# A change to a kernel

A Trainium2 kernel in Tile. Each change is traced through the code before it is run; then its result is given, and at the end why.

## The inputs

From the reference program:

~~~python
D_MODEL = 1024
BATCH = 1
SEQ = 512
DEPTH = 1
FOX_HEADS = 8
FOX_HEAD_DIM = 64
FOX_WIDTH = FOX_HEADS * FOX_HEAD_DIM
DIFF_HEADS = 4
DIFF_QK_DIM = 64
DIFF_V_DIM = 2 * DIFF_QK_DIM
DIFF_WIDTH = DIFF_HEADS * DIFF_V_DIM
BRANCH_WIDTH = 512
N_BRANCHES = 2
BLOCK_Q = 128
ROPE_THETA = 10000.0
NORM_EPS = 1e-6
SUBLN_EPS = 1e-5
SPLIT_SIZES = [
    FOX_WIDTH,
    FOX_WIDTH,
    FOX_WIDTH,
    FOX_HEADS,
    FOX_WIDTH,
    DIFF_HEADS * 2 * DIFF_QK_DIM,
    DIFF_HEADS * 2 * DIFF_QK_DIM,
    DIFF_WIDTH,
    DIFF_WIDTH,
    N_BRANCHES * D_MODEL,
]
N_IN = sum(SPLIT_SIZES)
SPLIT_POINTS = [int(v) for v in np.cumsum(SPLIT_SIZES)[:-1]]
MEM_LEN = 256
A_HEADS = 8
A_HEAD_DIM = 64
A_WIDTH = A_HEADS * A_HEAD_DIM
MOBA_BLOCK = 256
MOBA_TOPK = 3
Q_BLOCK = 128
G_HEADS = 4
G_WIDTH = D_MODEL - A_WIDTH
G_HEAD_V = G_WIDTH // G_HEADS
G_KEY_WIDTH = G_WIDTH // 2
G_HEAD_K = G_KEY_WIDTH // G_HEADS
G_GATE_RANK = 16
G_GATE_NORM = 16.0
G_CHUNK = 64
X_HEADS = 4
def setup_inputs(seed=0):
    out = dict(first_inputs(seed))
    for name, value in second_inputs(seed + 1).items():
        if name != "x":
            out[name + "_2"] = value
    return out
def setup_inputs(seed=0):
    import zlib
    import numpy as np
    out = dict(_drawn_inputs(seed))
    spreads = {}
    factors = {'b_gate_2': 3.925,
     'g_norm_2': 4.151,
     'norm_xattn_2': 8.0,
     'norm_mem_2': 8.0,
     'norm_mlp_2': 6.568}
    for name, (base, spread) in spreads.items():
        noise = np.random.default_rng([zlib.crc32(name.encode()), seed]).standard_normal(out[name].shape)
        drawn = base * np.exp(spread * noise) if base else spread * noise
        out[name] = __import__('jax').numpy.asarray(drawn.astype(out[name].dtype))
    for name, factor in factors.items():
        out[name] = (out[name] * factor).astype(out[name].dtype)
    return out
~~~

## The kernel

This version passes the check below. Parts that the changes do not touch are left out, as marked.

~~~python
import math
from contextlib import ExitStack
import numpy as np
import concourse.bass as bass
import concourse.tile as tile
from concourse import mybir
from concourse._compat import with_exitstack
from concourse.masks import make_identity
F32 = mybir.dt.float32
F32R = mybir.dt.float32r
U8 = mybir.dt.uint8
AF = mybir.ActivationFunctionType
# ... lines 13 to 15 left out
P = 128
T = 512
D = 1024
NT = T // P
# ... lines 20 to 24 left out
class Event:
    def __init__(self):
        self.at = None
class Weave:
    def __init__(self, tc):
        self.tc, self.nc = tc, tc.nc
        self.now, self.last = 0.0, None
        self.streams = []
# ... lines 33 to 39 left out
    def mm(self, o, lhsT, rhs, start, stop):
        self.nc.tensor.matmul(o, lhsT, rhs, start=start, stop=stop)
        n, m = o.free_size(), o.partition_size()
        if rhs.dtype == F32R:
            self._chain(max(n * 0.4219, 107 if m > 64 else 53))
        else:
            self._chain(4 * max(n * 0.4219, 53))
    def mm3(self, o, lh, ll, rh, rl, start, stop):
        self.mm(o, lh, rh, start, False)
        self.mm(o, lh, rl, False, False)
        self.mm(o, ll, rh, False, stop)
    def transpose(self, o, i, ident):
        self.nc.tensor.transpose(o, i, ident)
        self._chain(109)
    def add(self, gen, first=False):
        item = [gen, 0.0, None]
        self.streams.insert(0, item) if first else self.streams.append(item)
    def run(self):
        while self.streams:
            soonest = None
            for item in list(self.streams):
                gen, at, ev = item
                if ev is not None:
                    if ev.at is None:
                        continue
                    at = ev.at
                if at <= self.now:
                    try:
                        y = next(gen)
                        item[1], item[2] = (0.0, y) if isinstance(y, Event) else (self.now + (y or 0.0), None)
                    except StopIteration:
                        self.streams.remove(item)
                    break
# ... lines 73 to 78 stand in the diff
def two_block_kernel(ctx: ExitStack, tc: tile.TileContext, a: dict, out: bass.AP):
    nc = tc.nc
    x_in = a["x"][0]
    w_in, w_branch, w_out = a["w_in"][0], a["w_branch"][0], a["w_out"][0]
    w_in2, w_out2 = a["w_in_2"][0], a["w_out_2"][0]
    w_xq, w_xkv, w_xo = a["w_xq_2"][0], a["w_xkv_2"][0], a["w_xo_2"][0]
    w_up, w_down = a["w_up_2"][0], a["w_down_2"][0]
    const = ctx.enter_context(tc.tile_pool(name="const", bufs=1))
    wts = ctx.enter_context(tc.tile_pool(name="wts", bufs=4))
    big = ctx.enter_context(tc.tile_pool(name="big", bufs=1))
    small = ctx.enter_context(tc.tile_pool(name="small", bufs=8))
    dram = ctx.enter_context(tc.tile_pool(name="dram", bufs=1, space=DRAM))
    ps_acc = ctx.enter_context(tc.tile_pool(name="ps_acc", bufs=4, space=PSUM))
    ps = ctx.enter_context(ExitStack())
    ps_att = ps.enter_context(tc.tile_pool(name="ps_att", bufs=1, space=PSUM))
    pe = Weave(tc)
    def acc_bank():
        return ps_acc.tile([P, 512], F32, tag="acc", name="acc")
# ... lines 97 to 99 left out
        return ps_att.tile([P, 512], F32, tag="tp", name="tp")
    def av_bank():
        return ps_att.tile([P, 512], F32, tag="av", name="av")
    ident = const.tile([P, P], F32, name="ident")
# ... lines 104 to 113 left out
    def ev(name):
        return events.setdefault(name, Event())
    def done(name, after=0.0):
        ev(name).at = pe.now + after
    def split(h, l, src, scale=None):
        hf = h.bitcast(F32)
        if scale is None:
            nc.scalar.copy(h, src)
            nc.vector.tensor_tensor(l, src, hf, op=ALU.subtract)
        else:
            nc.scalar.activation(h, src, AF.Copy, scale=scale)
            nc.vector.scalar_tensor_tensor(l, src, scale, hf, op0=ALU.mult, op1=ALU.subtract)
    def pair(pool, shape, tag, bufs=1):
        h = pool.tile(shape, F32R, tag=tag + "_h", name=tag + "_h", bufs=bufs)
        l = pool.tile(shape, F32R, tag=tag + "_l", name=tag + "_l", bufs=bufs)
        return h, l
    queue, loaded = [], []
    AHEAD = 2
# ... lines 132 to 138 stand in the diff
        split(wh, wl, raw)
        loaded.append(tuple(z.rearrange("p (k c) -> p k c", c=c) for z in (wh, wl)))
    def ahead(n):
        while len(loaded) < n and queue:
# ... lines 143 to 146 left out
    class ProjT:
        def __init__(self, srcT, src, evac, need=(), name=None, lat=None, n=T, bank=None, parts=None):
            self.srcT, self.evac, self.need, self.name, self.lat, self.n = srcT, evac, need, name, lat or LATP, n
            self.kts = src.shape[0] // P
            cw = 1024 // self.kts
            self.blocks = [src[:, c:c + cw] for c in range(0, src.shape[1], cw)]
            self.cw, self.bank = cw, bank
            queue.extend(self.blocks)
        def part(self, acc, w, c, lo, hi):
            (xh, xl), (wh, wl) = self.srcT, w
            for k in range(self.kts):
                pe.mm3(acc[:, lo:hi], wh[:, k, c], wl[:, k, c], xh[:, k, lo:hi], xl[:, k, lo:hi],
                       k == 0, k == self.kts - 1)
                yield 0
        def run(self):
            for e in self.need:
                yield ev(e)
            m = 0
            for _ in self.blocks:
                w = next_w()
                for j in range(self.cw // P):
                    acc = (self.bank or acc_bank)()
                    yield from self.part(acc, w, slice(j * P, j * P + P), 0, self.n)
                    self.evac(m, acc[:, :self.n])
                    if self.name:
                        done(self.name if len(self.blocks) * self.cw == P else f"{self.name}{m}", self.lat)
                    m += 1
    class LateT:
        def __init__(self, jobs, first, last):
            self.jobs, self.first, self.last = jobs, first, last
# ... lines 177 to 191 left out
    class ProjN:
        def __init__(self, srcT, src, evac, need=(), tiles=None, name=None, nt=NT, depth=2, cut=0, knead=None,
                     kts=None, lat=2500.0):
            self.srcT, self.evac, self.need, self.tiles = srcT, evac, need, tiles
            self.name, self.nt, self.lat, self.cut, self.knead = name, nt, lat, cut, knead or {}
            self.n = src.shape[0] // (2 * P)
            self.flat = self.n - depth
            self.kts = kts or range(0, 2 * self.n, 2)
            queue.extend(src[k * P:(k + 2) * P, :] for k in self.kts)
# ... lines 201 to 242 left out
    class Do:
        def __init__(self, f):
            self.run = f
    def stream(jobs):
        for j in jobs:
            yield from j.run()
# ... lines 249 to 262 left out
    def gain(pool, ap, bufs=2):
# ... lines 264 to 266 left out
    def norm_t(pool, src, g, dst, t, name, lat, gap=1700.0, parts=None):
        xn = pool.tile([P, D], F32, tag="xn", name="xn", bufs=2)
        rs = rstd_of(parts or [sumsq(src, xn)])
        for c in (slice(0, 512), slice(512, D)):
            nc.vector.scalar_tensor_tensor(xn[:, c], src[:, c], rs, g[:, c], op0=ALU.mult, op1=ALU.mult)
        yield lat
        for k0 in range(0, 8, 4):
            tp = tp_bank()
            for k in range(4):
                pe.transpose(tp[:, k * P:k * P + P], xn[:, (k0 + k) * P:(k0 + k + 1) * P], ident)
            s = slice(t * P, t * P + P)
            split(dst[0][:, k0:k0 + 4, s], dst[1][:, k0:k0 + 4, s], tp.rearrange("p (k s) -> p k s", s=P))
            yield gap
        done(f"{name}{t}", 700.0)
# ... lines 281 to 294 stand in the diff
            return self.pool.tile([P, T], F32, tag=tag, name=tag, bufs=bufs)
        def gate(self, z):
            th = self.wk("th")
            nc.scalar.activation(th, z, AF.Tanh, scale=0.5)
            zg = self.pool.tile([P, T], F32, tag="zg", name="zg", bufs=self.zg_bufs)
            nc.vector.scalar_tensor_tensor(zg, th, 1.0, z, op0=ALU.add, op1=ALU.mult)
            return zg
        def probs(self, s, n, window):
            p = self.wk("p")
            m = small.tile([P, 1], F32, tag="m", name="m")
            nc.vector.tensor_tensor_reduce(out=p[:, :n], in0=s[:, :n], in1=window, scale=1.0, scalar=HUGE,
                                           op0=ALU.add, op1=ALU.min, accum_out=m)
            sm = small.tile([P, 1], F32, tag="sm", name="sm")
            nc.scalar.activation(p[:, :n], p[:, :n], AF.Exp, bias=m, scale=-1.0, accum_out=sm)
# ... lines 309 to 319 stand in the diff
            qs = slice(i * P, i * P + P)
            if extra is not None:
                pe.mm(s[:, :n], extra[0], extra[1][:, :n], True, False)
            pe.mm(s[:, :n], q[0][part, qs], k[0][part, :n], extra is None, False)
# ... lines 324 to 351 stand in the diff
        def log_sigmoid(self, zs, shape):
            nas = [self.wk("na")[:shape[0], :shape[1]] for _ in zs]
            for z, na in zip(zs, nas):
# ... lines 355 to 359 left out
                nc.vector.scalar_tensor_tensor(z, z, 0.0, na, op0=ALU.min, op1=ALU.subtract)
        def head_norms(self, os, gsc, zgs, dst, k0, eps, name):
            lns = []
# ... lines 363 to 369 stand in the diff
                pe.mm(ms, ones, sh, True, False)
                pe.mm(ms, ones, sl, False, True)
                ln = self.wk("ln")
                nc.scalar.activation(ln, ms, AF.Ln, bias=eps)
                lns.append(ln)
            for h, (o, ln, zg) in enumerate(zip(os, lns, zgs)):
# ... lines 376 to 378 left out
                split(dst[0][:, k0 + h, :], dst[1][:, k0 + h, :], o)
            done(name, 7000.0)
        def qk_evac(self, store, tag, scale):
            def f(n, acc):
                t = (self.qk(tag + "_h"), self.qk(tag + "_l"))
# ... lines 384 to 392 stand in the diff
                if nxt > i and any(ev(e).at is None or ev(e).at > pe.now for e in w["need"]):
                    break
                for e in w["need"]:
                    yield ev(e)
                with tc.high_priority():
# ... lines 398 to 433 stand in the diff
    mixT = pair(big, [P, 8, T], "mixT")
    def cols(base, t, n=1):
        return w_in[:, base + P * t:base + P * (t + n)]
    def cols2(base, t, n=1):
        return w_in2[:, base + P * t:base + P * (t + n)]
# ... lines 439 to 450 stand in the diff
            xt = n1.tile([P, D], F32, tag="xt", name="xt", bufs=4)
            nc.sync.dma_start(xt, x_in[t * P:t * P + P, :])
            xts.append(xt)
            if t == 0:
                g = gain(n1, a["g_pre"])
# ... lines 456 to 464 stand in the diff
        att = Att(a1, 8, 4)
        wf = a1.tile([P, 8, 8], F32, name="wf")
        nc.scalar.dma_start(wf, w_in[:, 1536:1544].rearrange("(k p) c -> p k c", p=P))
        wfh, wfl = pair(a1, [P, 8, 8], "wfs")
        split(wfh, wfl, wf)
        bf = a1.tile([8, 1], F32, name="bf")
        nc.scalar.dma_start(bf, a["b_forget"].rearrange("o h -> h o"))
        selr = a1.tile([P, 8], F32, name="selr")
        nc.scalar.dma_start(selr, a["c_sel"])
        sel = a1.tile([P, 8], F32R, name="sel")
        nc.vector.tensor_copy(sel, selr)
        crow = a1.tile([P, T], F32R, name="crow")
        nc.vector.memset(crow.bitcast(F32), 0.0)
        def forget():
            fs = sc_bank()
            for k in range(8):
                pe.mm3(fs[:8, :], wfh[:, k, :], wfl[:, k, :], hT[0][:, k, :], hT[1][:, k, :], k == 0, k == 7)
                yield 0
            cs = att.wk("cs")[:8, :]
            nc.vector.tensor_scalar(cs, fs[:8, :], bf, None, op0=ALU.add)
# ... lines 485 to 516 left out
        def rope_evac(store, tag, scale):
            def f(n, acc):
                raw, sw = att.wk("raw"), att.wk("sw")
# ... lines 520 to 529 left out
        def bias_rows():
            tab = a1.tile([32, 8], F32, name="tab")
            nc.scalar.dma_start(tab, a["rp_table_2"])
            for c0, c1 in ((0, 512), (512, NWIN)):
# ... lines 534 to 539 left out
                nc.vector.tensor_tensor(far, s[:8, :c1 - c0], far, op=ALU.add)
                nc.scalar.dma_start(rows[:, :, c0:c1], far.unsqueeze(1).to_broadcast([8, P, c1 - c0]))
            done("rows")
        qs, ks, zgs, dq, dk, dz = [], [], [], [], [], []
        def fox_qk(t):
            need = [f"foxs{t - 2}"] if t > 1 else []
            return [ProjT(hT, cols(0, t), att.qk_evac(qs, "q", -0.125), need, f"q{t}"),
                    ProjT(hT, cols(512, t), att.qk_evac(ks, "k", None), need, f"k{t}")]
        def fox_z(t):
            return [ProjT(hT, cols(1544, t), lambda n, acc: zgs.append(att.gate(acc)), name=f"z{t}")]
        jobs = [Do(forget)] + fox_qk(0) + fox_z(0) + fox_qk(1) + [Do(bias_rows)] + fox_z(1) + fox_z(2) + fox_z(3)
        jobs += fox_qk(2) + fox_qk(3)
        def diff_qk(h):
            need = [f"foxs{h + 2}"] if h < 2 else [f"diffs{h - 2}"]
            return [ProjT(hT, cols(2056, h), rope_evac(dq, "q", -0.125), need, f"dq{h}", 12000.0),
                    ProjT(hT, cols(2568, h), rope_evac(dk, "k", None), need, f"dk{h}", 12000.0)]
# ... lines 556 to 565 stand in the diff
                t = tgp.tile([P, T], F32, tag="tg", name="tg", bufs=5)
                nc.scalar.activation(t, acc, AF.Tanh, scale=0.5)
# ... lines 568 to 570 left out
        def b_evac(b, m0):
            def f(n, acc):
                t = th[b, m0 + n]
                nc.vector.scalar_tensor_tensor(t, t, 1.0, acc, op0=ALU.add, op1=ALU.mult)
                if b == 1:
                    nc.gpsimd.tensor_tensor(t, t, th[0, m0 + n], op=ALU.add)
                    split(mT[0][:, m0 + n, :], mT[1][:, m0 + n, :], t, 0.5)
            return f
        def gates(c, b):
            return [ProjT(hT, cols(4104 + 1024 * b, 2 * c, 2), g_evac(b, 2 * c))]
        def branch(b, c, need=()):
# ... lines 582 to 588 stand in the diff
            u = {"need": [f"q{t}", f"k{t}", "crow"], "n": 128 * (i + 1)}
            part = slice(64 * (h % 2), 64 * (h % 2) + 64)
            def scores():
                s, n = att.scores(qs[t], ks[t], part, i, (sel[:, h:h + 1].to_broadcast([P, P]), crow))
                if h % 2 and i == NT - 1:
                    done(f"foxs{t}")
# ... lines 595 to 610 stand in the diff
        def diff_unit(h, i, os=[]):
            u = {"need": [f"dq{h}", f"dk{h}"] + ["fox3"] * (h + i == 0), "n": 128 * (i + 1) + 300}
            def scores():
                pr = []
                for b in range(2):
                    s, n = att.scores(dq[h], dk[h], slice(64 * b, 64 * b + 64), i)
                    pr.append(att.probs(s, n, win[:, T - n:]))
                if i == NT - 1:
                    done(f"diffs{h}")
                (p1, r1), (p2, r2) = pr
# ... lines 621 to 637 stand in the diff
        mT += pair(m1, [P, 8, T], "mT")
        gp = gain(m1, a["g_post"])
        gn = gain(m1, a["norm_mix_2"])
        ys = [m1.tile([P, D], F32, tag="y", name="y", bufs=4) for _ in range(NT)]
        xts, yss = {}, {}
        def y_norm(t, y):
            yn = m1.tile([P, D], F32, tag="xn", name="yn", bufs=2)
            rs = rstd_of(yss[t])
            for c, e in ((slice(0, 512), nc.gpsimd), (slice(512, D), nc.vector)):
                nc.vector.scalar_tensor_tensor(yn[:, c], y[:, c], rs, gp[:, c], op0=ALU.mult, op1=ALU.mult)
                e.tensor_tensor(y[:, c], yn[:, c], xts[t][:, c], op=ALU.add)
            nc.scalar.dma_start(x1[t * P:t * P + P, :], y)
            yield from norm_t(m1, y, gn, hT, t, "h2_", 11000.0, 1800.0)
        def y_evac(c):
            def f(t, acc):
                s = slice(512 * c, 512 * c + 512)
                yss.setdefault(t, []).append(sumsq(acc, ys[t][:, s]))
                nc.scalar.copy(ys[t][:, s], acc)
                if c == 1:
                    xts[t] = m1.tile([P, D], F32, tag="xt", name="xt", bufs=1)
                    nc.scalar.dma_start(xts[t], x_in[t * P:t * P + P, :])
                    pe.add(y_norm(t, ys[t]), True)
            return f
        jobs = branch(1, 0, ["dn1"])
        for c in range(1, 4):
# ... lines 663 to 670 stand in the diff
    tgs.close()
    with tc.tile_pool(name="a2", bufs=1) as a2:
        att = Att(a2, 8, 4)
        gn2 = a2.tile([P, 1], F32, name="gn2")
        nc.scalar.dma_start(gn2, a["g_norm_2"].rearrange("o e -> e o"))
        nc.vector.tensor_scalar(gn2, gn2, 0.5, None, op0=ALU.mult)
        eps6 = a2.tile([P, 1], F32, name="eps6")
        nc.vector.memset(eps6, 1e-6)
        msk = a2.tile([P, 8, P], U8, name="msk")
        for i in range(2):
            mraw = att.wk("mraw")
            nc.scalar.dma_start(mraw, a["c_lvl"][:, 512 * i:512 * i + 512])
            nc.vector.tensor_copy(msk[:, 4 * i:4 * i + 4, :], mraw.rearrange("p (l c) -> p l c", c=P))
        wg = att.wk("wg")[:, :P].rearrange("p (k c) -> p k c", c=16)
        nc.scalar.dma_start(wg, w_in2[:, 2560:2576].rearrange("(k p) c -> p k c", p=P))
        wgh, wgl = pair(a2, [P, 8, 16], "wgs")
        split(wgh, wgl, wg)
        wu = att.wk("wu")[:16, :256]
        nc.scalar.dma_start(wu, a["w_gate_up_2"][0])
        wuh, wul = pair(a2, [16, 256], "wus")
        split(wuh, wul, wu)
        bg = a2.tile([P, 2], F32, name="bg")
        nc.scalar.dma_start(bg, a["b_gate_2"][0].rearrange("(t p) -> p t", p=P))
        qg, kg, bc, tots, tot2s, zgs = [], [], [], [], [], []
        def decays():
            keep = att.wk("keep")
            nc.vector.memset(keep, 1.0)
            nc.vector.memset(keep.rearrange("p (a b) -> p a b", b=P)[:, :, 0:1], 0.0)
            yield ev("h2_3")
            gl = sc_bank()
# ... lines 701 to 708 stand in the diff
            for t in range(2):
                s = sc_bank()
                c = slice(t * P, t * P + P)
                pe.mm3(s, wuh[:, c], wul[:, c], glh, gll, True, True)
                z = att.wk("za")
                nc.vector.tensor_scalar(z, s, bg[:, t:t + 1], None, op0=ALU.add)
                zs.append(z)
                yield 0
            att.log_sigmoid(zs, (P, T))
            for t in range(2):
                b = a2.tile([P, T], F32, name=f"bc{t}")
                nc.vector.tensor_tensor_scan(b, keep, zs[t], 0.0, op0=ALU.mult, op1=ALU.add)
                bc.append(b)
                tot = a2.tile([P, NT + 1], F32, name=f"tot{t}")
                nc.vector.tensor_scalar(tot[:, :NT], b.rearrange("p (b c) -> p b c", c=P)[:, :, P - 1], 1.0 / 16, None, op0=ALU.mult)
# ... lines 724 to 754 left out
        def gla_scores():
            for t in range(2):
                for h in (2 * t, 2 * t + 1):
                    at = a2.tile([P, NT, P], F32, tag="at", name="at", bufs=4)
# ... lines 759 to 761 left out
            pend = []
            for i, (t, l, w) in enumerate(todo):
                for e in (f"qg{t}", f"kg{t}", f"b{t}"):
                    yield ev(e)
                while len(pend) < 2 and i + len(pend) < len(todo) and todo[i + len(pend)][0] == t:
                    _, l2, w2 = todo[i + len(pend)]
                    pend.append(level(t, w2) if w2 else (None, 0.0))
                dd, at = pend.pop(0)
# ... lines 770 to 774 left out
        def across(t):
            q, k, b = qg[t], kg[t], bc[t]
            e1, e2 = att.wk("e1"), att.wk("e2")
# ... lines 778 to 786 left out
            nc.scalar.activation(e2[:, 0:P], b[:, 0:P], AF.Exp, scale=-1.0 / 16, bias=tot2s[t])
            nc.scalar.activation(e2[:, P:2 * P], b[:, P:2 * P], AF.Exp, scale=-1.0 / 16, bias=tots[t][:, 1:2])
            nc.scalar.activation(e2[:, 2 * P:3 * P], b[:, 2 * P:3 * P], AF.Exp, scale=1.0 / 16)
            nc.scalar.activation(e2[:, 3 * P:], b[:, 3 * P:], AF.Exp, scale=1.0 / 16, bias=tots[t][:, 2:3])
            nc.gpsimd.tensor_tensor(e2[:, :2 * P], e2[:, :2 * P], k[:, :2 * P], op=ALU.mult)
            nc.vector.tensor_tensor(e2[:, 2 * P:], e2[:, 2 * P:], q[:, 2 * P:], op=ALU.mult)
            done(f"gla{t}", 6000.0)
            return e1, e2
        def gla_out():
            yield ev("levels")
            es = [across(t) for t in range(2)]
            os = []
            for h in range(4):
# ... lines 800 to 805 stand in the diff
                    pe.mm(s1[:, i * P:i * P + P], e1[part, i * P:i * P + P], e1[part, (i + 1) * P:(i + 2) * P], True, True)
                for i in range(2):
                    pe.mm(s2[:, i * 256:i * 256 + 256], e2[part, i * P:i * P + P], e2[part, 2 * P:], True, True)
                split(*att.pts(0, 0, NT, 1, 1), ats[h])
                split(*att.pts(0, 1, 2, 2, 2), s1.rearrange("p (b u c) -> p b u c", u=2, c=P)[:, :, 0, :])
# ... lines 811 to 827 stand in the diff
            part = slice(64 * (h % 2), 64 * (h % 2) + 64)
            def scores():
                if i == 0:
                    for g in ([0, 1] if h == 0 else [h + 1] if h < 7 else []):
                        wns[g] = att.wk("wn")
                        nc.scalar.dma_start(wns[g], bass.AP(rows.tensor, rows.offset + g * P * NWIN + 127,
                                                            [[NWIN - 1, P], [1, T]]))
                s, n = att.scores(qs[t], ks[t], part, i)
                if h % 2 and i == NT - 1:
                    done(f"mobas{t}")
# ... lines 838 to 856 stand in the diff
            return [ProjT(hT, cols2(0, t), att.qk_evac(qs, "q", -0.125), need, f"mq{t}"),
                    ProjT(hT, cols2(512, t), att.qk_evac(ks, "k", None), need, f"mk{t}")]
        def gqk(t):
            return [ProjT(hT, cols2(1536, t), gl_evac(qg, ["q_h", "k_h"][t], 0.125), name=f"qg{t}"),
                    ProjT(hT, cols2(1792, t), gl_evac(kg, ["q_l", "k_l"][t], 1.0), name=f"kg{t}")]
# ... lines 862 to 874 stand in the diff
        pe.run()
    vps.close()
    xres = ctx.enter_context(tc.tile_pool(name="xres", bufs=1)).tile([P, NT, D], F32, name="xres")
    nc.scalar.dma_start(xres, x1.rearrange("(t p) d -> p t d", p=P))
    def add_res(pool, g, name, lat, gap):
        parts = {}
        def evac(c):
            def f(t, acc):
                y = xres[:, t, 512 * c:512 * c + 512]
                nc.vector.tensor_tensor(y, acc, y, op=ALU.add)
                parts.setdefault(t, []).append(sumsq(y, acc))
                if c == 1:
                    pe.add(norm_t(pool, xres[:, t, :], g, hT, t, name, lat, gap, parts[t]), True)
            return f
        return evac
    with ExitStack() as xa:
# ... lines 891 to 893 left out
        with tc.tile_pool(name="x2n", bufs=1) as x2n:
# ... lines 895 to 897 left out
            def mem_norms():
                for t in range(2):
                    xt = x2n.tile([P, D], F32, tag="xt", name="xt", bufs=2)
                    nc.scalar.dma_start(xt, a["mem_2"][0][t * P:t * P + P, :])
                    yield from norm_t(x2n, xt, gm, memT, t, "mem", 16000.0 if t == 0 else 8000.0)
            def vx_evac(c):
                def f(t, acc):
                    s = slice(512 * c, 512 * c + 512)
                    split(vx[0][:, t, s], vx[1][:, t, s], acc)
# ... lines 907 to 910 left out
            jobs = [Do(out2[0].rest), out2[1]]
            jobs.append(ProjT(memT, w_xkv[:, :D], lambda n, acc: split(kx[0][:, n, :], kx[1][:, n, :], acc),
                              ["mem0", "mem1"], "kx", n=256))
            jobs += [ProjN(memT, w_xkv[:, D + 512 * c:D + 512 * c + 512], vx_evac(c), nt=2, name=f"vx{c}") for c in range(2)]
            pe.add(mem_norms())
            pe.add(stream(jobs))
# ... lines 917 to 922 stand in the diff
                    qx[h] = pair(x2, [P, 2, T], "qx", bufs=2)
                split(qx[h][0][:, n, :], qx[h][1][:, n, :], acc, 1.0 / 16)
            return f
        def cross_unit(h, i):
            u = {"need": [f"qx{h}_1"] + [f"h3_{t}" for t in range(4)], "n": 256}
            qi = slice(i * P, i * P + P)
            def scores():
                q = qx[h]
                s = sc_bank()
                for d in range(2):
                    pe.mm3(s[:, :256], q[0][:, d, qi], q[1][:, d, qi], kx[0][:, 2 * h + d, :], kx[1][:, 2 * h + d, :],
                           d == 0, d == 1)
                if i == NT - 1:
                    done(f"cxs{h}")
                m = small.tile([P, 1], F32, tag="m", name="m")
                nc.vector.tensor_reduce(m, s[:, :256], axis=mybir.AxisListType.X, op=ALU.max, negate=True)
                p = x2.tile([P, 256], F32, tag="px", name="px", bufs=3)
                sm = small.tile([P, 1], F32, tag="sm", name="sm")
                nc.scalar.activation(p, s[:, :256], AF.Exp, bias=m, accum_out=sm)
                r = small.tile([P, 1], F32, tag="r", name="r")
# ... lines 943 to 949 stand in the diff
                tp = tp_bank()
# ... lines 951 to 958 stand in the diff
                    for j in range(2):
                        pe.mm3(av, vx[0][:, j, c], vx[1][:, j, c], pt[0][:, j, :], pt[1][:, j, :], j == 0, j == 1)
                    split(mixT[0][:, 2 * h + d, :], mixT[1][:, 2 * h + d, :], av)
                    if d == 0:
                        yield 1800.0
                done(f"cx{h}")
                done(f"cxo{h}", 3000.0)
            u["scores"], u["turn"] = scores, turn
            if i == NT - 1:
                u["out"] = out
            return u
        jobs = [ProjT(hT, w_xq[:, 256 * h:256 * h + 256], q_evac(h),
                      [f"h3_{t}" for t in range(4)] + ([f"cxs{h - 2}"] if h > 1 else []), f"qx{h}_") for h in range(4)]
        gml = gain(x2, a["norm_mlp_2"], bufs=1)
# ... lines 973 to 979 stand in the diff
    ps_up = ctx.enter_context(tc.tile_pool(name="ps_up", bufs=4, space=PSUM))
    with tc.tile_pool(name="f2", bufs=1) as f2:
        gf = gain(f2, a["norm_final_2"].rearrange("(o d) -> o d", o=1), bufs=1)
        uT = pair(f2, [P, 16, T], "uT")
        def up_bank():
            return ps_up.tile([P, 512], F32, tag="up", name="up")
        def u_evac(m):
            def f(n, acc):
# ... lines 988 to 990 left out
                split(uT[0][:, m, :], uT[1][:, m, :], r)
# ... lines 992 to 1009 left out
        jobs = []
# ... lines 1011 to 1057 left out
~~~

## The check

Each version is built for the chip and then run in the instruction-level simulator with its race detector on. The run must end, and the outputs must be finite and agree with the reference within bounds. A version can fail by a data race, a semaphore race, a deadlock, NaN or inf, wrong values, a read of memory that it has not written, or a refusal by the build. The simulator fills memory that was never written with NaN and refuses most reads of bytes that still belong to an earlier tile. Tile gives a tile its slot at its first write; tiles of one tag take their slots in the order in which the code first writes them, while other ready work may be reordered; a deadlock over slots is found when the kernel is built.

## Change 1, to the kernel above

~~~diff
--- before.py
+++ after.py
@@ -73,6 +73,7 @@
                 soonest = at if soonest is None else min(soonest, at)
             else:
                 assert soonest is not None, "streams wait for each other"
+                assert self.now < 4e6
                 IDLE.append((self.now, soonest - self.now))
                 self.now = soonest
 @with_exitstack
@@ -132,7 +133,7 @@
     LAT1, LATO, LATP = 4500.0, 4000.0, 4000.0
     def load_w(src):
         k, c = src.shape[0] // P, src.shape[1]
-        raw = wts.tile([P, k * c], F32, tag="raw", name="raw", bufs=3)
+        raw = wts.tile([P, k * c], F32, tag="raw", name="raw", bufs=2)
         nc.sync.dma_start(raw.rearrange("p (k c) -> p k c", c=c), src.rearrange("(k p) c -> p k c", p=P))
         wh = wts.tile([P, k * c], F32R, tag="wh", name="wh")
         wl = wts.tile([P, k * c], F32R, tag="wl", name="wl")
@@ -281,14 +282,16 @@
     class Att:
         def __init__(self, pool, wk_bufs, zg_bufs):
             self.pool, self.wk_bufs, self.zg_bufs = pool, wk_bufs, zg_bufs
-            self.ptt = pair(pool, [P, 1664], "pt")
+            self.ptt = pair(pool, [P, 2560], "pt")
+            self.free = [0, 1]
         def pts(self, j, i, nj=1, step=1, istep=0, w=P):
             return [bass.AP(z.tensor, z.offset + 384 * j + P * i, [list(z.ap[0]), [384 * step + P * istep, nj], [1, w]])
                     for z in self.ptt]
-        def row(self, j):
-            return [z[:, 512 * j:512 * j + T - P * j] for z in self.ptt]
-        def wk(self, name="wk"):
-            return self.pool.tile([P, T], F32, tag="wk", name=name, bufs=self.wk_bufs)
+        def row(self, j, b):
+            o = 2048 - 384 * j if b else 512 * j
+            return [z[:, o:o + T - P * j] for z in self.ptt]
+        def wk(self, name="wk", dtype=F32):
+            return self.pool.tile([P, T], dtype, tag="wk", name=name, bufs=self.wk_bufs)
         def qk(self, tag, dtype=F32R):
             return self.pool.tile([P, T], dtype, tag=tag, name=tag, bufs=2)
         def o(self, tag="o", bufs=2):
@@ -309,11 +312,17 @@
             r = small.tile([P, 1], F32, tag="r", name="r")
             nc.vector.reciprocal(r, sm)
             return p, r
-        def transposed(self, p, i):
+        def transposed(self, p, i, b):
             tp = tp_bank()
             for j in range(i + 1):
-                pe.transpose(tp[:, j * P:j * P + P], p[:, j * P:j * P + P], ident)
-            split(*self.pts(0, i, i + 1), tp[:, :(i + 1) * P].rearrange("p (j s) -> p j s", s=P))
+                k = i - j if b else j
+                pe.transpose(tp[:, k * P:k * P + P], p[:, j * P:j * P + P], ident)
+            if b:
+                pts = [bass.AP(z.tensor, z.offset + 2048 - 384 * i, [list(z.ap[0]), [512, i + 1], [1, P]])
+                       for z in self.ptt]
+            else:
+                pts = self.pts(0, i, i + 1)
+            split(*pts, tp[:, :(i + 1) * P].rearrange("p (j s) -> p j s", s=P))
         def scores(self, q, k, part, i, extra=None):
             n = (i + 1) * P
             s = sc_bank()
@@ -324,28 +333,29 @@
             pe.mm(s[:, :n], q[0][part, qs], k[1][part, :n], False, False)
             pe.mm(s[:, :n], q[1][part, qs], k[0][part, :n], False, True)
             return s, n
-        def values64(self, v, h, u):
+        def values64(self, v, h, u, b):
             part = slice(64 * (h % 2), 64 * (h % 2) + 64)
             av = av_bank()
-            vv = v.rearrange("p t (h c) -> p t h c", c=P)
+            vv = [z.rearrange("p (h c) -> p h c", c=P)[:, h, :] for z in v]
             for j in range(NT):
                 c = slice(j * P, T)
-                ph, pl = self.row(j)
+                ph, pl = self.row(j, b)
                 if j == 0:
-                    pe.mm(av, vv[:, 0, h, :], ph, True, False)
-                pe.mm(av[:64, c], vv[:, j, h, :64], pl, False, False)
+                    pe.mm(av, vv[0], ph, True, False)
+                pe.mm(av[:64, c], vv[j][:, :64], pl, False, False)
                 if j > 0:
-                    pe.mm(av[:, c], vv[:, j, h, :], ph, False, j == NT - 1)
+                    pe.mm(av[:, c], vv[j], ph, False, j == NT - 1)
+            self.free.append(b)
             lo = self.wk("lo")
             nc.scalar.copy(lo[:64, :], av[64:, :])
             nc.vector.tensor_tensor(u[part, :], av[:64, :], lo[:64, :], op=ALU.add)
-        def values128(self, v, h):
+        def values128(self, v, h, b):
             av = av_bank()
             for j in range(NT):
                 c = slice(j * P, T)
                 e = slice(h * P, h * P + P)
-                e2 = slice(512 + h * P, 512 + h * P + P)
-                pe.mm3(av[:, c], v[:, j, e], v[:, j, e2], *self.row(j), j == 0, j == NT - 1)
+                pe.mm3(av[:, c], v[0][:, j, e], v[1][:, j, e], *self.row(j, b), j == 0, j == NT - 1)
+            self.free.append(b)
             o = self.o()
             nc.scalar.copy(o, av)
             return o
@@ -363,7 +373,7 @@
             for o in os:
                 sq = self.wk("sq")
                 nc.scalar.activation(sq, o, AF.Square)
-                sh, sl = pair(self.pool, [P, T], "sqs")
+                sh, sl = self.wk("sqh", F32R), self.wk("sql", F32R)
                 split(sh, sl, sq)
                 yield 6500.0
                 ms = sc_bank()
@@ -384,9 +394,15 @@
                 split(t[0], t[1], acc, scale)
                 store.append(t)
             return f
-    def attention(units, ahead_of):
+    def attention(free, units, ahead_of, behind):
         lat1 = lambda u: LAT1 + 4.0 * u["n"]
-        pend, nxt, out = [], 0, None
+        pend, nxt, out, b = [], 0, None, None
+        def finish():
+            o, at, b, _ = out
+            yield max(0.0, at - pe.now)
+            for e in o.get("vneed", ()):
+                yield ev(e)
+            yield from o["out"](b) or ()
         for i, u in enumerate(units):
             while nxt < len(units) and nxt <= i + ahead_of:
                 w = units[nxt]
@@ -398,36 +414,30 @@
                     pend.append((w["scores"](), pe.now + lat1(w)))
                 nxt += 1
                 yield 0
-            if out is not None:
-                o, at = out
-                yield max(0.0, at - pe.now)
-                for e in o.get("vneed", ()):
-                    yield ev(e)
-                yield from o["out"]() or ()
+            if out is not None and (i - out[3] > behind or "out" in u):
+                yield from finish()
                 out = None
                 yield 0
             st, at = pend.pop(0)
             yield max(0.0, at - pe.now)
-            for e in u.get("tneed", ()):
-                yield ev(e)
+            if b is None:
+                while not [z for z in free if z or "keep0" not in u or ev(u["keep0"]).at]:
+                    yield 300.0
+                b = max(free) if "keep0" in u else free[0]
+                free.remove(b)
             with tc.high_priority():
-                u["turn"](st)
+                u["turn"](st, b)
             if "out" in u:
-                out = (u, pe.now + LATO)
+                out, b = (u, pe.now + LATO, b, i), None
             yield 0
-        if out is not None:
-            o, at = out
-            yield max(0.0, at - pe.now)
-            for e in o.get("vneed", ()):
-                yield ev(e)
-            yield from o["out"]() or ()
+        yield from finish()
     def v64_evac(v):
         def f(t, acc):
-            vv = v[0][:, t, :].rearrange("p (h c) -> p h c", c=P)
+            vv = v[t].rearrange("p (h c) -> p h c", c=P)
             split(vv[:, :, :64], vv[:, :, 64:], acc.rearrange("p (h c) -> p h c", c=64))
         return f
     def v128_evac(v):
-        return lambda t, acc: split(v[0][:, t, :512], v[0][:, t, 512:], acc)
+        return lambda t, acc: split(v[0][:, t, :], v[1][:, t, :], acc)
     rows = dram.tile([8, P, NWIN], F32, name="rows")
     x1 = dram.tile([T, D], F32, name="x1")
     hT = pair(big, [P, 8, T], "hT")
@@ -439,12 +449,13 @@
     def sub(z, k0, n):
         return z[0][:, k0:k0 + n, :], z[1][:, k0:k0 + n, :]
     vps = ctx.enter_context(ExitStack())
-    vpool = vps.enter_context(tc.tile_pool(name="vpool", bufs=1))
-    def new_v():
-        return vpool.tile([P, NT, 1024], F32R, tag="v", name="v", bufs=1)
+    vt = vps.enter_context(tc.tile_pool(name="vpool", bufs=1)).tile([P, NT, 1024], F32R, name="v")
+    v1 = [mixT[t // 2][:, 4 + 2 * (t % 2):6 + 2 * (t % 2), :].rearrange("p a b -> p (a b)") for t in range(NT)]
+    v2 = vt[:, :, :512], vt[:, :, 512:]
+    v3 = sub(mixT, 0, 4)
+    v4 = [vt[:, t, :] for t in range(NT)]
     tgs = ctx.enter_context(ExitStack())
     tgp = tgs.enter_context(tc.tile_pool(name="tgp", bufs=1))
-    va, vb = [], []
     with tc.tile_pool(name="n1", bufs=2) as n1:
         xts = []
         for t in range(NT):
@@ -456,9 +467,8 @@
         def first_norms():
             for t in range(NT):
                 yield from norm_t(n1, xts[t], g, hT, t, "h1_", lat=6000.0 if t == 0 else 1000.0, gap=1200.0)
-        va.append(new_v())
         pe.add(first_norms())
-        pe.add(stream([ProjN(hT, w_in[:, 1024:1536], v64_evac(va), tiles=[f"h1_{t}" for t in range(NT)],
+        pe.add(stream([ProjN(hT, w_in[:, 1024:1536], v64_evac(v1), tiles=[f"h1_{t}" for t in range(NT)],
                              name="va", depth=4)]))
         pe.run()
     with tc.tile_pool(name="a1", bufs=1) as a1:
@@ -556,10 +566,6 @@
         def diff_z(h):
             need = [f"fox{h + 1}"] if h < 3 else ["dn0"]
             return [ProjT(hT, cols(3592, h), lambda n, acc: dz.append(att.gate(acc)), need, name=f"dz{h}")]
-        def take_vb():
-            vb.append(new_v())
-            return
-            yield
         th = {}
         def g_evac(b, m0):
             def f(n, acc):
@@ -582,7 +588,7 @@
             return [ProjT(sub(mixT, 4 * b, 4), w_branch[b][:, 256 * c:256 * c + 256], b_evac(b, 2 * c), need,
                           name=f"br{b}{c}_")]
         jobs += diff_qk(0) + diff_z(0) + diff_qk(1)
-        jobs += [Do(take_vb), ProjN(hT, w_in[:, 3080:3592], v128_evac(vb), ["fox3"], name="vb")]
+        jobs += [ProjN(hT, w_in[:, 3080:3592], v128_evac(v2), name="vb")]
         jobs += diff_z(1) + gates(0, 0) + diff_qk(2) + diff_z(2) + gates(0, 1) + diff_qk(3) + diff_z(3) + branch(0, 0)
         def fox_unit(h, i, us={}):
             t = h // 2
@@ -595,16 +601,16 @@
                 p, r = att.probs(s, n, win[:, T - n:])
                 nc.vector.tensor_scalar(p[:, :n], p[:, :n], r, None, op0=ALU.mult)
                 return p
-            def out():
+            def out(b):
                 if h % 2 == 0:
                     us[t] = att.o()
-                att.values64(va[0], h, us[t])
+                att.values64(v1, h, us[t], b)
                 if h % 2:
                     z = us[t]
                     nc.vector.tensor_tensor(z, z, zgs[t], op=ALU.mult)
                     split(mixT[0][:, t, :], mixT[1][:, t, :], z, 0.5)
                     done(f"fox{t}")
-            u["scores"], u["turn"] = scores, lambda p: att.transposed(p, i)
+            u["scores"], u["turn"] = scores, lambda p, b: att.transposed(p, i, b)
             if i == NT - 1:
                 u["out"], u["vneed"] = out, ["va", f"z{t}"]
             return u
@@ -621,17 +627,17 @@
                 nc.vector.tensor_scalar(p2[:, :n], p2[:, :n], r2, lam, op0=ALU.mult, op1=ALU.mult)
                 nc.vector.scalar_tensor_tensor(p1[:, :n], p1[:, :n], r1, p2[:, :n], op0=ALU.mult, op1=ALU.subtract)
                 return p1
-            def out():
-                os.append(att.values128(vb[0], h))
+            def out(b):
+                os.append(att.values128(v2, h, b))
                 done(f"diff{h}")
                 if h % 2:
                     pe.add(att.head_norms(os[h - 1:h + 1], gs, dz[h - 1:h + 1], mixT, 3 + h, eps5, f"dn{h // 2}"), True)
-            u["scores"], u["turn"] = scores, lambda p: att.transposed(p, i)
+            u["scores"], u["turn"] = scores, lambda p, b: att.transposed(p, i, b)
             if i == NT - 1:
                 u["out"], u["vneed"] = out, ["vb", f"dz{h}"] + ([f"dn{h // 2 - 1}"] if h > 1 else [])
             return u
-        pe.add(attention([fox_unit(h, i) for h in range(8) for i in range(NT)], 2))
-        pe.add(attention([diff_unit(h, i) for h in range(4) for i in range(NT)], 1))
+        pe.add(attention(att.free, [fox_unit(h, i) for h in range(8) for i in range(NT)], 2, 1))
+        pe.add(attention(att.free, [diff_unit(h, i) for h in range(4) for i in range(NT)], 1, 1))
         pe.add(stream(jobs))
         pe.run()
     with tc.tile_pool(name="m1", bufs=1) as m1:
@@ -663,8 +669,7 @@
             jobs += gates(c, 0) + gates(c, 1) + branch(0, c) + branch(1, c)
         for c in range(2):
             jobs.append(ProjN(mT, w_out[:, 512 * c:512 * c + 512], y_evac(c), knead={3: "br13_1"}, depth=4 * c))
-        vg, va = [new_v()], []
-        jobs.append(ProjN(hT, w_in2[:, 2048:2560], v128_evac(vg), tiles=[f"h2_{t}" for t in range(NT)],
+        jobs.append(ProjN(hT, w_in2[:, 2048:2560], v128_evac(v3), tiles=[f"h2_{t}" for t in range(NT)],
                           name="vg", depth=4))
         pe.add(stream(jobs))
         pe.run()
@@ -701,8 +706,7 @@
             for k in range(8):
                 pe.mm3(gl[:16, :], wgh[:, k, :], wgl[:, k, :], hT[0][:, k, :], hT[1][:, k, :], k == 0, k == 7)
                 yield 0
-            gls = pair(a2, [P, T], "sqs")
-            glh, gll = gls[0][:16, :], gls[1][:16, :]
+            glh, gll = att.wk("glh", F32R)[:16, :], att.wk("gll", F32R)[:16, :]
             split(glh, gll, gl[:16, :])
             yield 2500.0
             zs = []
@@ -800,6 +804,9 @@
                 t = h // 2
                 e1, e2 = es[t]
                 yield ev(f"gla{t}")
+                while 0 not in att.free:
+                    yield 300.0
+                att.free.remove(0)
                 part = slice(64 * (h % 2), 64 * (h % 2) + 64)
                 s1, s2 = sc_bank(), sc_bank()
                 for i in (0, 2):
@@ -811,17 +818,13 @@
                 split(*att.pts(0, 2, 2, 1, 0, 256), s2.rearrange("p (b c) -> p b c", c=256))
                 yield 4000.0
                 yield ev("vg")
-                os.append(att.values128(vg[0], h))
+                os.append(att.values128(v3, h, 0))
                 done(f"go{h}")
                 yield 0
                 if h % 2:
                     yield ev(f"rg{t}_1")
                     yield from att.head_norms(os[h - 1:], gn2, zgs[h - 1:h + 1], mixT, 3 + h, eps6, f"gn{t}")
         qs, ks = [], []
-        def take_va():
-            va.append(new_v())
-            return
-            yield
         def moba_unit(h, i, us={}, wns={}):
             t = h // 2
             u = {"need": [f"mq{t}", f"mk{t}"] + ["rows"] * (h + i == 0), "n": 128 * (i + 1)}
@@ -838,19 +841,19 @@
                 p, r = att.probs(s, n, wns[h][:, T - n:])
                 nc.vector.tensor_scalar(p[:, :n], p[:, :n], r, None, op0=ALU.mult)
                 return p
-            def out():
+            def out(b):
                 if h % 2 == 0:
                     us[t] = att.o("mo", 1)
-                att.values64(va[0], h, us[t])
+                att.values64(v4, h, us[t], b)
                 if h % 2:
                     split(mixT[0][:, t, :], mixT[1][:, t, :], us[t])
                     done(f"moba{t}")
                     done(f"mo{t}", 2500.0)
-            u["scores"], u["turn"] = scores, lambda p: att.transposed(p, i)
-            if h + i == 0:
-                u["tneed"] = ["go3"]
+            u["scores"], u["turn"] = scores, lambda p, b: att.transposed(p, i, b)
+            if i == 0:
+                u["keep0"] = "go3"
             if i == NT - 1:
-                u["out"], u["vneed"] = out, ["mva"]
+                u["out"], u["vneed"] = out, ["mva"] + ["go3"] * (h == 1)
             return u
         def mq(t):
             need = ["gla1"] if t == 1 else [f"mobas{t - 2}"] if t > 1 else []
@@ -862,13 +865,13 @@
         def rg(t):
             return [ProjT(hT, cols2(2576, 2 * t, 2), lambda n, acc: zgs.append(att.gate(acc)), name=f"rg{t}_")]
         jobs = [Do(decays)] + gqk(0) + gqk(1) + mq(0) + rg(0) + rg(1) + mq(1)
-        jobs += [Do(take_va), ProjN(hT, w_in2[:, 1024:1536], v64_evac(va), ["go3"], name="mva")]
+        jobs += [ProjN(hT, w_in2[:, 1024:1536], v64_evac(v4), name="mva")]
         jobs += mq(2) + mq(3)
         out2 = [ProjN(mixT, w_out2[:, 512 * c:512 * c + 512], None, cut=0 if c else 3, depth=4 * c, kts=[4, 6, 0, 2],
                       need=["gn0", "gn1"]) for c in range(2)]
         out2[0].knead = {2: "mo1", 3: "mo3"}
         jobs.append(Do(out2[0].first))
-        pe.add(attention([moba_unit(h, i) for h in range(8) for i in range(NT)], 2))
+        pe.add(attention(att.free, [moba_unit(h, i) for h in range(8) for i in range(NT)], 2, 1))
         pe.add(gla_out())
         pe.add(gla_scores())
         pe.add(stream(jobs))
@@ -917,6 +920,7 @@
             pe.run()
         x2 = xa.enter_context(tc.tile_pool(name="x2b", bufs=1))
         qx, pts = {}, {}
+        free = [0, 1]
         def q_evac(h):
             def f(n, acc):
                 if n == 0:
@@ -943,7 +947,7 @@
                 nc.vector.reciprocal(r, sm)
                 nc.vector.tensor_scalar(p, p, r, None, op0=ALU.mult)
                 return p
-            def turn(p):
+            def turn(p, b):
                 if i == 0:
                     pts[h] = pair(x2, [P, 2, T], "ptx", bufs=2)
                 pt = pts[h]
@@ -951,8 +955,9 @@
                 for j in range(2):
                     pe.transpose(tp[:, j * P:j * P + P], p[:, j * P:j * P + P], ident)
                 split(pt[0][:, :, qi], pt[1][:, :, qi], tp[:, :256].rearrange("p (j s) -> p j s", s=P))
-            def out():
+            def out(b):
                 pt = pts[h]
+                free.append(b)
                 for d in range(2):
                     av = av_bank()
                     c = slice(256 * h + d * P, 256 * h + d * P + P)
@@ -973,7 +978,7 @@
         ro = add_res(x2, gml, "h4_", 4500.0, 1000.0)
         res = [ProjN(mixT, w_xo[:, 512 * c:512 * c + 512], ro(c), knead={} if c else {1: "cxo1", 2: "cxo2", 3: "cxo3"},
                      depth=4 * c) for c in range(2)]
-        pe.add(attention([cross_unit(h, i) for h in range(4) for i in range(NT)], 2))
+        pe.add(attention(free, [cross_unit(h, i) for h in range(4) for i in range(NT)], 2, 1))
         pe.add(stream(jobs + res))
         pe.run()
     ps.close()
~~~

### Trace

1. The hunks in order.
- An `assert self.now < 4e6` joins `run`.
- `raw` goes from 3 to 2 slots.
- `ptt` widens from 1664 to 2560 columns, with a host list `free = [0, 1]` and a bank argument in `row`, `transposed`, `values64` and `values128`.
- `wk` takes a dtype. `sqs` becomes two `wk` tiles, and so do `glh`/`gll`.
- `attention` gets `free` and `behind`, and delays an output past the first turn of the next head.
- V moves: v1 in `mixT` k 4..7, v2 and v4 in `vt`, v3 in `mixT` k 0..3.
- The waits `fox3` (vb), `go3` (mva) and `tneed` go; `keep0` and a `go3` in `vneed` come.
- Cross attention gets its own `free`.

2. `raw`: is a 2-slot ring enough? `split(wh, wl, raw)` is traced directly after the load, so each raw tile ends without needing a later raw tile. This costs prefetch time only.

3. Do the two P banks overlap? `row(j,0)` covers [0,512), [512,896), [1024,1280), [1536,1664). `row(j,1)` starts at 2048-384j and covers [2048,2560), [1664,2048), [1280,1536), [896,1024). These eight ranges are disjoint and end at 2560.

4. Does `transposed` with b=1 hit them? Block (j,i) belongs at 2048-384j+128(i-j) = 2048+128i-512j. With k=i-j the written address is 2048-384i+512k, the same number. For i=3, k=0 gives j=3 at 896, and k=3 gives j=0 at 2432, the last block of row 0. For i=0 it is 2048. `tp` slot k holds block j=i-k, so data and address agree. With b=0, 384j+128i is 512j+128(i-j).

5. GLA writes bank 0 through `pts`: blocks 512b, then 128 and 1152, then 256..511 and 640..895. All lie in bank 0 rows, and all ten blocks are covered. `values128(v3, h, 0)` reads nothing unwritten.

6. V shapes. v1[t] is two adjacent 512-wide slices, hence [P,1024], and `c=P` gives 8 heads with hi in 64 columns and lo in 64. `v4[t]` is `vt[:, t, :]`, the same form. v2 and v3 are pairs of [P,4,512], and `v128_evac` writes exactly what `values128` reads. `mixT` is created above the new names.

7. Who overwrites v1? `head_norms` writes k 4..7 (k0 = 4, 6). It is added by the diff outputs, and diff unit 0 needs "fox3", done after the last `values64(v1, ...)`. Fox outputs write k 0..3 only, so v1 survives its readers. The vb projection without "fox3" writes `vt`, which v1 no longer uses.

8. Who overwrites v3? It is written after `branch(0, 3)` in the same job stream, so the WAR is traced in order and Tile orders it. The first moba write to `mixT[0][:, t, :]` comes at h=1, whose `vneed` has "go3", done after the last `values128(v3, ...)`. GLA norms write k 4..7. v4 overwrites `vt` after v2's readers in the a1 phase. These moves close.

9. `attention` control. Head 0 takes free[0]=0 and its output is recorded with index 3. At unit 4, 4-3=1 is not above 1, so head 1 takes bank 1. At unit 5 `finish()` runs and returns bank 0. The final head runs `finish()` after the loop. In `finish`, `b` is local, so the current head's bank is kept. The tuple with `b` is built before `b` becomes None.

10. Can fox and diff each hold one bank and wait? Diff scores need "fox3", set in the last fox output after `free.append(b)`. Diff therefore takes its first bank with both free.

11. Moba beside GLA. With `keep0` and go3 open, only bank 1 qualifies. Head 0 takes it and unit 4 loops on `yield 300.0`. GLA takes and returns bank 0 four times. After go3, `max(free)` is 0 and head 1 proceeds. GLA waits for `rg0_1`, and its jobs stand before anything that needs a moba event; `mq(1)` waits for "gla1", set in `across`. No host cycle appears, and now stays far below 4e6 on the scale of these delays.

12. Slots of `wk` in a2, 8 in all. While moba waits at unit 4 the live tiles are p4, p5, p6, wn1 and wn2, so five. Before, at unit 0, they were p0, p1, p2, wn0 and wn1, also five. GLA's second `e1`, `e2` make seven. In `head_norms` the old need beyond those was `ln` plus `sq`, a count of nine, which exceeds the constant that passed.

13. Resolving that count: some tile must end earlier, or later heads' matmuls that read `e1`/`e2` must be reached first. Lines 97 to 99 (the score banks) and 376 to 378 are left out, so this cannot be settled. The new demand is `ln`, `sq`, `sqh` and `sql`, two slots more. `sq` ends after the split and `sqh`/`sql` after the two `ones` matmuls. This is a real deadlock risk over slots, not a proven cycle.

14. `glh`/`gll` in `decays`: live are `keep`, `glh`, `gll` and one `za`, four. The `na` pair follows the last use of `glh`. All fit in eight. As float32r tiles written by `split` they are legal matmul operands, as the old ones were.

15. Space per partition: `ptt` adds 2·896·4 = 7168 bytes; `sqs` gives back 4096 and `raw` 4096. That is 1024 bytes less in a1 and a2, and 4096 less where no Att lives.

16. Cross attention: `ptx` has 2 slots. Head h+1 turns once before the output of h, so two live. Head h+2 starts after output h. Each `out` appends its bank. This closes.

17. Weighing: addresses, moved V buffers and events all check. The riskiest new access is v3 in `mixT` k 0..3, closed by `["go3"] * (h == 1)`. The remaining fault is a slot deadlock in `wk`, possible but unproven. The forecast is a pass, with deadlock as the main alternative.

Verdict before the run: it passes the check (chance of passing: 66 in 100).

### Result

The version deadlocked.

~~~text
DeadlockException: Deadlock detected!
Tile sqh_5170 (needed by I-5172, InstTensorCopy from kernel.py::122) is waiting for a slot of tag 'wk' of pool 'a2' (bufs=8); all of that tag's slots are held by e1_5040, e2_5041, p_4734, p_4764, p_4827, sq_5168, wn_4645, wn_4728.
Tile wh_5464 (needed by I-5466, InstTensorCopy from kernel.py::122) is waiting for a slot of tag 'wh' (without tag= or offset=, a tile's tag is its name) of pool 'wts' (bufs=4); all of that tag's slots are held by wh_5130, wh_5190, wh_5220, wh_5363.
Tile raw_5549 (needed by I-5550, InstDMACopy from kernel.py::137) is waiting for a slot of tag 'raw' (without tag= or offset=, a tile's tag is its name) of pool 'wts' (bufs=2); all of that tag's slots are held by raw_5462, raw_5468.
If the tiles on a line above must be live at the same time, raise bufs= for their tag or give some of them another tag.
  line 1059, in kernel: with tile.TileContext(nc) as tc:
~~~

## Why change 1 failed

Another version passed the same check. Against the failing version (the hunks that bear on the fault; 3 others are left out):

~~~diff
--- before.py
+++ after.py
@@ -280,8 +280,8 @@
             yield gap
         done(f"{name}{t}", 700.0)
     class Att:
-        def __init__(self, pool, wk_bufs, zg_bufs):
-            self.pool, self.wk_bufs, self.zg_bufs = pool, wk_bufs, zg_bufs
+        def __init__(self, pool, wk_bufs, p_bufs, zg_bufs):
+            self.pool, self.wk_bufs, self.p_bufs, self.zg_bufs = pool, wk_bufs, p_bufs, zg_bufs
             self.ptt = pair(pool, [P, 2560], "pt")
             self.free = [0, 1]
         def pts(self, j, i, nj=1, step=1, istep=0, w=P):
@@ -303,7 +303,7 @@
             nc.vector.scalar_tensor_tensor(zg, th, 1.0, z, op0=ALU.add, op1=ALU.mult)
             return zg
         def probs(self, s, n, window):
-            p = self.wk("p")
+            p = self.pool.tile([P, T], F32, tag="p", name="p", bufs=self.p_bufs)
             m = small.tile([P, 1], F32, tag="m", name="m")
             nc.vector.tensor_tensor_reduce(out=p[:, :n], in0=s[:, :n], in1=window, scale=1.0, scalar=HUGE,
                                            op0=ALU.add, op1=ALU.min, accum_out=m)
@@ -675,7 +675,7 @@
         pe.run()
     tgs.close()
     with tc.tile_pool(name="a2", bufs=1) as a2:
-        att = Att(a2, 8, 4)
+        att = Att(a2, 6, 3, 2)
         gn2 = a2.tile([P, 1], F32, name="gn2")
         nc.scalar.dma_start(gn2, a["g_norm_2"].rearrange("o e -> e o"))
         nc.vector.tensor_scalar(gn2, gn2, 0.5, None, op0=ALU.mult)
@@ -832,7 +832,7 @@
             def scores():
                 if i == 0:
                     for g in ([0, 1] if h == 0 else [h + 1] if h < 7 else []):
-                        wns[g] = att.wk("wn")
+                        wns[g] = a2.tile([P, T], F32, tag="wn", name="wn", bufs=2)
                         nc.scalar.dma_start(wns[g], bass.AP(rows.tensor, rows.offset + g * P * NWIN + 127,
                                                             [[NWIN - 1, P], [1, T]]))
                 s, n = att.scores(qs[t], ks[t], part, i)
~~~

The fault is a circular wait over the 8 slots of tag `wk` in pool `a2`. `sh, sl = self.wk("sqh", F32R), self.wk("sql", F32R)` moved two tiles from their own `sqs` tags into `wk`.

Moba head 0 takes bank 1. Head 1 then loops at unit 4 on `ev(u["keep0"]).at`, with "go3" unset. By then `ahead_of` 2 has traced the scores of units 4, 5 and 6, leaving three `p` tiles, and `wns[1]` and `wns[2]` are held. The separated ids `wn_4645` and `wn_4728` fit this.

The `e1`/`e2` still held are likely those of t = 1, for GLA heads 2 and 3. "go3" follows `yield from att.head_norms(...)` for heads 0 and 1. There 3 + 2 + 2 + 1 (`sq`) = 8, and `sqh` finds no slot. `sq` ends only after `split(sh, sl, sq)`, which writes `sqh` and `sql`. The `wh` and `raw` lines are likely consequences.

The repair gives `p` and `wn` their own tags, with 3 and 2 slots. The 6 `wk` slots then cover `e1`, `e2`, `ln`, `sq`, `sqh` and `sql`. That removes the cycle. The rule, that a slot must be free at first write, comes from the check and the message.

On a chip. The build stops while the instructions are being ordered, so no program exists and nothing reaches a chip.

The trace in hindsight. Step 13 went wrong, after step 12 had gathered nearly every tile in the message. Step 12 counted seven held tiles, then found nine for the old kernel and let that clash weaken the count. Step 13 wrote "This is a real deadlock risk over slots, not a proven cycle" and assumed that something would end earlier.

The first pass of `for o in os:` needed its own sum. In the old kernel it was 7 + `sq` = 8, which fits. In the new one it was 7 + `sq` + `sqh` + `sql` = 10. The nine belongs to the second pass. What freed a slot there in the old kernel is not shown. In code order the `s1` and `s2` banks of heads 2 and 3, whose matmuls read `e1`/`e2`, come after the second pass's `ms = sc_bank()`, so those matmuls are not an evident way out.

Following who frees each tile shows the likely cycle in code order: `p` waits for a turn after "go3", and "go3" waits for `head_norms`. Step 17 then chose a pass against its own open count. Step 2 holds, since `raw` only queues behind. Steps 3 to 11 and the bytes of step 15 recount correctly.

To carry over. When tiles move from their own tags into a shared ring, sum the live tiles at each first write, taking the other streams stopped at their event waits. For each holder, name the event that frees it, and check whether that event lies behind the tile that is waiting.
